# A change to a kernel

A Trainium2 kernel in raw Bass. Each change is traced through the code before it is run; then its result is given, and at the end why.

## The inputs

From the reference program:

~~~python
D_MODEL = 1024
BATCH = 1
SEQ = 1024
DEPTH = 1
CHUNK = 64
Q_BLOCK = 128
SGU_CHUNK = 128
HEAD_DIM = 64
D_ATTN = D_MODEL // 2
N_ATTN_HEADS = D_ATTN // HEAD_DIM
D_SGU = D_MODEL // 2
SGU_GROUP_DIM = 64
N_SGU_GROUPS = D_SGU // SGU_GROUP_DIM
D_MIX = D_ATTN + D_SGU
D_IN = 3 * D_ATTN + N_ATTN_HEADS + 2 * D_SGU
D_FF = -(-8 * D_MODEL // (3 * 256)) * 256
EPS = 1e-6
CTX_LEN = 256
GRID_W = 64
N_HEADS = 16
N_KV_HEADS = 4
GROUP = N_HEADS // N_KV_HEADS
HEAD_DIM_2 = D_MODEL // N_HEADS
ATTN_WIDTH = N_HEADS * HEAD_DIM_2
KV_WIDTH = N_KV_HEADS * HEAD_DIM_2
WINDOW = 128
ROPE_BASE = 10000.0
CONV_WIDTH = D_MODEL
CONV_SIZE = 3
N_EXPERTS = 16
EXPERT_FF = D_MODEL
CAPACITY_FACTOR = 2
N_MOD = 6
IN_WIDTH = ATTN_WIDTH + 2 * KV_WIDTH + 3 * CONV_WIDTH + 2 * D_MODEL
NEG_INF = -1e30
_drawn_inputs = setup_inputs
def setup_inputs(seed=0):
    out = dict(first_inputs(seed))
    for name, value in second_inputs(seed + 1).items():
        if name != "x":
            out[name + "_2"] = value
    return out
def setup_inputs(seed=0):
    import zlib
    import numpy as np
    out = dict(_drawn_inputs(seed))
    spreads = {}
    factors = {'sgu_ln_g': 4.874,
     'sgu_ln_b': 8.0,
     'ctx_2': 20.699,
     'b_mod_2': 3.038,
     'norm1_g_2': 7.39,
     'attn_sink_2': 8.0,
     'norm2_g_2': 51.621,
     'final_norm_g_2': 7.518,
     'c_ctx_2': 5.181,
     'w_proj_attn_2': 3.121}
    for name, (base, spread) in spreads.items():
        noise = np.random.default_rng([zlib.crc32(name.encode()), seed]).standard_normal(out[name].shape)
        drawn = base * np.exp(spread * noise) if base else spread * noise
        out[name] = jnp.asarray(drawn.astype(out[name].dtype))
    for name, factor in factors.items():
        out[name] = (out[name] * factor).astype(out[name].dtype)
    return out
~~~

## The kernel

This version passes the check below. Parts that the changes do not touch are left out, as marked.

~~~python
from contextlib import ExitStack
import numpy as np
import concourse.bass as bass
from concourse import mybir
F32 = mybir.dt.float32
F32R = mybir.dt.float32r
U32 = mybir.dt.uint32
ALU = mybir.AluOpType
ACT = mybir.ActivationFunctionType
AX = mybir.AxisListType
KB = 256
EPS = 1e-6
# ... lines 13 to 15 left out
AR0 = 48
SHARED = {
    "pe_once": "f_acc vec_turned kc_acc ws_turned sg_acc top_turned top_reversed tn_turned pc_acc",
    "act_once": "act_in kc_out_a ws_out_a sink_exp rows_out",
    "dve_once": "setup_bs setup_vec gate gate_c kc_out_v ws_masked ws_out_v zb_clear rows_sum rows_gain "
                "st_sum_v softmax lg_raw lg_shifted lc_out wr_gain sh2_spread a2_cols top top_idf top_taken chosen idx_out "
# ... lines 22 to 28 left out
    "scaled_p": "at_scaled_p xt1_diff_p",
    "high": "x_high at_high zu_high xn2_high h_high md_high tn_high o2_high y_high m2_high xe_high hb_high",
    "low": "x_low at_low zu_low xn2_low h_low o2_low y_low m2_low hb_low xe_low md_low tn_low",
    "s_acc": "s1_acc s2_acc", "s_max": "s1_max s2_max", "s_exp": "s1_exp s2_exp",
    "p_turned": "p1_turned p2_turned", "p_out_a": "p1_out_a p2_out_a", "p_out_v": "p1_out_v p2_out_v",
# ... lines 34 to 42 stand in the diff
    "load0": "x_in0 h_in0 q_in0", "load10": "cs_in ws_in wd_in2 k_in", "mod0": "mod_raw0 wd_in3 y_back0", "mod1": "mod_raw1 wd_in4 y_back1", "ln_dma": "ln_in wd_in5 grow_in",
    "xast0": "xa_st0 dn_add_T0 rope_st0", "xast1": "xa_st1 dn_add_Tb rope_st1", "xast2": "xa_st2 dn_add_Tc rope_st2",
    "xhst0": "xh_st0 dn_add_S0 x2n_st0", "xhst1": "xh_st1 dn_add_Sb x2n_st1", "xhst2": "xh_st2 dn_add_Sc",
    "w_raw0": "w_raw0 rest_in", "w_raw1": "w_raw1 aside1", "x_dma": "wd_in6", "y_dma": "wd_in7", "st0": "y_st0 h_st0 pc_st0", "st1": "y_st1 h_st1 pc_st1",
    "gl0": "gl0 ct_in1", "gl1": "gl1 ct_in2",
# ... lines 48 to 63 left out
    def then_inc(self, sem, by):
        return self
class Engine:
    def __init__(self, name, e, marks):
        self.name, self.e, self.marks, self.seen = name, e, marks, {}
        self.turn, self.freed, self.kept = 0, [None] * 8, ()
    def did(self, name, *key):
        return self._counted(name, key, 1)
# ... lines 72 to 80 left out
    def wait_ge(self, name, *key):
        m = self.marks
        if self.e is None:
            return
        value = m.value[(name, *key)] if key or name[-1] != "~" else m.counted(name)
        sem = m.sem(name)
        if self.seen.get(sem.name, 0) < value:
            self.e.wait_ge(sem, value)
            self.seen[sem.name] = value
    def bank(self, *freed_by):
        while self.turn % 8 in self.kept:
            self.turn += 1
        b = self.turn % 8
        self.turn += 1
        self.take(b, *freed_by)
        return b
# ... lines 97 to 100 left out
    def matmul(self, o, l, r, first, last, **k):
        return Unsent() if self.e is None else self.e.matmul(o, l, r, start=first, stop=last, **k)
    def transpose(self, o, i, ident):
        return Unsent() if self.e is None else self.e.transpose(o, i, ident)
    def activation(self, o, i, fn, **k):
        return Unsent() if self.e is None else self.e.activation(o, i, fn, **k)
    def tensor_tensor(self, o, a, b, op):
        return Unsent() if self.e is None else self.e.tensor_tensor(o, a, b, op)
# ... lines 109 to 111 left out
        return Unsent() if self.e is None else self.e.scalar_tensor_tensor(out=o, in0=a, scalar=s, in1=b, op0=op0, op1=op1, **k)
# ... lines 113 to 116 left out
    def tensor_copy(self, o, i):
        return Unsent() if self.e is None else self.e.tensor_copy(o, i)
# ... lines 119 to 122 left out
    def memset(self, o, v):
        return Unsent() if self.e is None else self.e.memset(o, v)
    def iota(self, o, **k):
        return Unsent() if self.e is None else self.e.iota(o, allow_small_or_imprecise_dtypes=True, **k)
    def affine_select(self, **k):
        return Unsent() if self.e is None else self.e.affine_select(**k)
# ... lines 129 to 143 left out
        return Unsent() if self.e is None else self.e.dma_start(o, i, accum_op=ALU.add)
# ... lines 145 to 152 left out
def cols(ap, n):
    return ap.unsqueeze(2).to_broadcast([ap.shape[0], ap.shape[1], n])
def wrows(w, c0, n, k0=0, nk=8):
    return w[k0 * 128:(k0 + nk) * 128, c0:c0 + n].rearrange("(k p) n -> p k n", p=128)
def tile128(i):
    return slice(i * 128, (i + 1) * 128)
def half512(h):
    return slice(h * 512, (h + 1) * 512)
# ... lines 161 to 166 left out
):
    ctx = ExitStack()
    with ctx:
        def sb(name, shape, dt=F32):
            return ctx.enter_context(nc.sbuf_tensor(name, shape, dt))
# ... lines 172 to 182 left out
        base = -(-nc.sbuf_base // 32) * 32
        sb("M", [128, int(SLAB * KB)])
        pieces = {}
        def piece(kb, n, dt):
            at_ = (int(kb * KB), n, dt)
            if at_ not in pieces:
                assert at_[0] + n <= SLAB * KB, (kb, n)
                pieces[at_] = nc.alloc_sbuf_tensor_at(f"m{len(pieces)}", [128, n], dt, offset=base + 4 * at_[0])
            return pieces[at_][:]
# ... lines 192 to 206 stand in the diff
        def rr(kb, *dims):
            return shaped(piece(AR0 + kb, int(np.prod(dims)), F32R), dims)
        sil = [ar(152, 512), ar(154, 512)]
        V_MIX, V_OUT, V_FFN, V_C, V_CC, V_CW = 0, 8, 16, 24, 32, 40
# ... lines 211 to 218 left out
        def rows4(w, c0, k0, nk=4, gain=None):
            WT.append(([(whole, wrows(w, c0, 512, k0, nk))], nk, 512, None if gain is None else gain + k0))
        def pair(wa, ca, cb_, gain=None):
# ... lines 222 to 226 left out
        pair(wi, 0, 512, V_MIX)
# ... lines 228 to 230 left out
        for c0 in (128, 256, 384):
            W_QK.append(len(WT))
            pair(wi, c0, 512 + c0, V_MIX)
# ... lines 234 to 242 left out
        for c in range(22):
            pair(w_gate_up[0], c * 128, 2816 + c * 128)
# ... lines 245 to 251 left out
        for kind, j in ST:
# ... lines 253 to 261 left out
            elif kind == "u":
                pair(w2, 1536 + j * 128, 3584 + j * 128)
# ... lines 264 to 279 left out
        def w_raw(n):
            _, nk, cols_, _ = WT[n]
            return piece(8 * (n % 2), 2048, F32)[:, 0:nk * cols_].rearrange("p (k n) -> p k n", n=cols_)
        def w_split(n):
            _, nk, cols_, _ = WT[n]
            kb = 16 + 16 * (n % 2) if n < W_O2 + 2 else AR0 + 88 + 16 * (n - W_O2 - 2)
            s, lo = piece(kb, 4096, F32R), 2048 if nk * cols_ > 1024 else 1024
# ... lines 287 to 293 left out
        def w_high(act, n, k0=0, k1=8):
# ... lines 295 to 310 left out
        def w_low(dve, n, k0=0, k1=8):
# ... lines 312 to 328 left out
        bank_of = {}
        def feat_group(pe, n, mt, h, rhs, sem, key, freed_by, ready=None):
            H, L = w_split(n)
            b = pe.bank(*freed_by)
# ... lines 333 to 342 left out
        def tok_group(pe, n, i, k0, nk, K, lhs, sem, key, freed_by, wk0=0):
# ... lines 344 to 351 left out
        def ps(sem, *key):
            return PS[:, bank_of.get((sem, *key), 0), :]
        def turn4(pe, src, k0, m, sem, key, freed_by):
            b = pe.bank(*freed_by)
# ... lines 356 to 361 left out
        ssq, ssum, rs8 = sm(8, 2), sm(8), sm(8)
        one, bfc = sm(1), sm(1)
# ... lines 364 to 375 left out
        def sums4(dve, h0, two, ss=None, sq=None):
            ss, sq = ssum if ss is None else ss, ssq if sq is None else sq
            s4 = slice(h0, h0 + 4)
# ... lines 379 to 390 left out
        st6, mv, zr = sm(6), sm(16), sm(8)
# ... lines 392 to 403 left out
        def setup_pool(pool):
            pool.memset(ident, 0.0).then_inc(*pool.did("pool_order~"))
            pool.wait_ge("pool_order~")
            pool.affine_select(out=ident, in_=ident, compare_op=ALU.not_equal, fill=1.0, base=0,
                               pattern=[[-1, 128]], channel_multiplier=1).then_inc(*pool.did("masks", "ident"))
            pool.memset(negm, 0.0).then_inc(*pool.did("pool_order~"))
            pool.wait_ge("pool_order~")
            pool.affine_select(out=negm, in_=negm, compare_op=ALU.is_ge, fill=NEG, base=0,
                               pattern=[[-1, 128]], channel_multiplier=1).then_inc(*pool.did("masks", "negm"))
            pool.memset(one, 1.0).then_inc(*pool.did("masks", "one"))
        def setup_act(act):
# ... lines 415 to 422 left out
            act.wait_ge("masks", "one")
            act.activation(tab, one, ACT.Sqrt).then_inc(*act.did("act_table"))
# ... lines 425 to 502 left out
        def setup_pe(pe):
            pe.wait_ge("masks", "ident")
# ... lines 505 to 512 left out
            b = pe.bank(*q1_out(0))
# ... lines 514 to 572 left out
        def in_pe(pe):
# ... lines 574 to 580 left out
            pe.turn = 0
# ... lines 582 to 593 left out
        def in_dve(dve):
# ... lines 595 to 605 left out
            dve.wait_ge("masks", "one")
# ... lines 607 to 619 left out
        nms, rsum = sm(2, 16), sm(2, 16)
        rinv = sm(16)
        nm1, rsum1, rinv1 = sm(4, 2), sm(2, 4, 2), sm(8)
# ... lines 623 to 639 left out
        def qk1(pe, s):
# ... lines 641 to 647 left out
            for c0 in range(0, n, 512):
                wd = min(512, n - c0)
                for a in range(2):
                    hp = slice(64 * a, 64 * a + 64)
                    t = pe.matmul(PS[:, score_banks1(s, a)[c0 // 512], 0:wd], q[hp, tile128(i)], k[hp, c0:c0 + wd], True, True,
                                  skip_group_check=True)
            t.then_inc(*pe.did("s1_acc", s))
        def turn1(pe, s, c):
            p, i, n = step1(s)
            f, m = chunks1(s)[c]
            b = 4 + pe.turn % 2
            pe.turn += 1
# ... lines 660 to 667 left out
        def values1(pe, s):
# ... lines 669 to 675 left out
            for k in range(i + 1):
                for a in range(2):
                    t = pe.matmul(PS[64 * a:64 * a + 64, 7, tile128(i % 4)], v1[:, k, (2 * p + a) * 64:(2 * p + a + 1) * 64],
                                  PT1[:, a * (i + 1) + k, :], k == 0, k == i, skip_group_check=True)
            t.then_inc(*pe.did("o1_acc", s))
        def turn_o1(pe, g):
            b = 4 + pe.turn % 2
# ... lines 683 to 812 left out
        def attn1_pool(pool):
            for s in range(NS1):
# ... lines 815 to 818 left out
                else:
                    pool.wait_ge(f"cb_in{p % 2}", p)
                    pool.wait_ge("masks", "negm")
# ... lines 822 to 1168 left out
        def mod_sum_pe(pe, n):
            b = pe.bank("mod_row", *MOD_PAIRS[n][1])
            pe.wait_ge("masks", "one")
# ... lines 1172 to 1525 left out
        def down_pe(pe):
            for P in DN_ORDER:
                added = P in ("P2", "P3")
                for t in range(11):
# ... lines 1530 to 1532 left out
                    for i in range(4):
# ... lines 1534 to 1536 left out
                        mm3(pe, PS[:, b, :], (ah[:, tile128(i)], al[:, tile128(i)]), (bh, bl), t == 0 and not added, t == 10,
                            **(dict(skip_group_check=True) if added else {})).then_inc(*pe.did("dn_acc", n, i))
# ... lines 1539 to 2352 left out
        def second_act(act):
# ... lines 2354 to 2422 left out
            act.activation(tab, one, ACT.Exp).then_inc(*act.did("act_table"))
# ... lines 2424 to 2556 left out
        sinkr, esk, nsink = sm(16), sm(16), sm(16)
        S2 = [[ar(32 + 5 * i + 2.5 * a, 640) for a in range(2)] for i in range(3)] + [[ar(54.5, 640), ar(61, 640)]]
        PT2 = [piece(24 + 16 * a, 2048, F32).rearrange("p (k n) -> p k n", n=512) for a in range(2)]
        PT5 = piece(4, 1024, F32).rearrange("p (a n) -> p a n", n=512)
# ... lines 2561 to 2635 left out
        def qk2(pe, s):
# ... lines 2637 to 2641 left out
            for x, (a, b, lo, hi) in enumerate(QK_PIECES):
                hi = min(hi, n)
                if lo < hi:
                    hp = slice(64 * a, 64 * a + 64)
# ... lines 2646 to 2648 left out
                    t = pe.matmul(scores2(s + b, a, lo, hi), q2_of(i)[hp, 4 * pr + j + b, :], keys, True, True, skip_group_check=True)
# ... lines 2650 to 2652 left out
        def turn_bank(pe):
            pe.turn += 1
            return 5 if pe.turn % 2 else 7
# ... lines 2656 to 2670 left out
        def values2(pe, g):
# ... lines 2672 to 2677 left out
            for n, j in enumerate(ks):
                for a in range(2):
                    vs = slice((2 * pr + a) * 64, (2 * pr + a + 1) * 64)
                    val = vc[:, int(j[1]), vs] if isinstance(j, str) else v2[:, j, vs]
                    rows = PT2[a][:, n, :] if n < 4 else PT5[:, a, :]
                    t = pe.matmul(PS[64 * a:64 * a + 64, 7, :], val, rows, n == 0, n == len(ks) - 1, skip_group_check=True)
# ... lines 2684 to 2704 left out
        def mix_pe(pe):
# ... lines 2706 to 2714 left out
            for s in range(0, NS2, 2):
# ... lines 2716 to 2719 left out
                if s % 4 == 0:
                    pe.turn = 0
# ... lines 2722 to 2733 left out
            pe.turn = 0
            sums2(pe, 15)
            pe.turn = 0
# ... lines 2737 to 2758 left out
        def sink_exp(act, g):
            hs = slice(8 * (g % 2), 8 * (g % 2) + 8)
# ... lines 2761 to 2809 left out
        def sink_arg(dve, g):
            i, hs = g // 2, slice(8 * (g % 2), 8 * (g % 2) + 8)
            dve.wait_ge("s2_max", 4 * g + 3, 1)
            dve.tensor_tensor(esk[:, hs], sinkr[:, hs], nms[:, i % 2, hs], ALU.add).then_inc(*dve.did("sink_arg", g))
        def row_sums2(dve, g):
            i, hs = g // 2, slice(8 * (g % 2), 8 * (g % 2) + 8)
# ... lines 2816 to 2866 left out
        def mix_masks(pool):
            pool.wait_ge("st_acc", LAST, "P2")
            pool.memset(amask, 0.0).then_inc(*pool.did("pool_order~"))
            pool.memset(amask0, 0.0).then_inc(*pool.did("pool_order~"))
            pool.wait_ge("pool_order~")
            pool.affine_select(out=amask[:, 256:384], in_=amask[:, 256:384], compare_op=ALU.is_ge, fill=NEG, base=0,
                               pattern=[[1, 128]], channel_multiplier=-1).then_inc(*pool.did("amask", 0))
            pool.affine_select(out=amask[:, 512:640], in_=amask[:, 512:640], compare_op=ALU.is_ge, fill=NEG, base=0,
                               pattern=[[-1, 128]], channel_multiplier=1).then_inc(*pool.did("amask", 1))
            pool.affine_select(out=amask0[:, 384:512], in_=amask0[:, 384:512], compare_op=ALU.is_ge, fill=NEG, base=0,
                               pattern=[[-1, 128]], channel_multiplier=1).then_inc(*pool.did("amask", 2))
        def mix_pool(pool):
            for s in range(NS2):
# ... lines 2880 to 2882 left out
                if s % 4 == 3:
                    g = s // 4
                    hs = slice(8 * (g % 2), 8 * (g % 2) + 8)
# ... lines 2886 to 2992 left out
                pool.dma_start(a2raw[0:8, a, :], rows_dram[0, 1024 * c:1024 * c + 1024].rearrange("(k p) -> k p", p=128)).then_inc(
                    *pool.landed("grows_in"))
            for i in range(NT):
                residual_store(pool, i)
# ... lines 2997 to 3008 stand in the diff
        tab = sm(1)
# ... lines 3010 to 3040 stand in the diff
            n = 128 * (i + 1)
            own = slice(n - 128, n)
            dve.wait_ge("row_turned", i)
            dve.wait_ge(*softmax_of(i))
            dve.wait_ge("masks", "tri")
            if i > 1:
                dve.wait_ge("rank_over", i - 1)
            dve.wait_ge("dve_order~")
            dve.scalar_tensor_tensor(compared[:, 0:n], ranked[:, 0:n], first_column(i), one.to_broadcast([128, n]), ALU.is_ge,
                                     ALU.mult, accum_out=n_ge[:, i:i + 1]).then_inc(*dve.did("rank_compared", i))
            dve.scalar_tensor_tensor(same, ranked[:, own], first_column(i), tri, ALU.is_equal, ALU.mult,
                                     accum_out=n_eq[:, i:i + 1]).then_inc(*dve.did("dve_order~"))
            dve.wait_ge("rank_compared", i)
            dve.wait_ge("dve_order~")
            dve.scalar_tensor_tensor(rank[:, i:i + 1], n_ge[:, i:i + 1], float(128 * (7 - i)), n_eq[:, i:i + 1], ALU.add,
                                     ALU.subtract).then_inc(*dve.did("rank_own", i))
        def rank_tally(dve, i):
            dve.wait_ge("rank_over", i)
            dve.wait_ge("rank_own", i)
            if i > 1:
                dve.wait_ge("ranked", i - 1)
            dve.tensor_tensor(rank[:, 0:i], rank[:, 0:i], ps("rank_over", i)[:, 0:i], ALU.subtract).then_inc(*dve.did("ranked", i))
        def aff_of(i):
            return aff2[:, i % 4, 16 * (i // 4):16 * (i // 4) + 16]
        def m2lhs(k, i):
            return m2h[:, k, tile128(i)], m2l[:, k, tile128(i)]
        def x3T_out(i, k0):
            return ("x3T_out_a" if k0 else "x3T_out_v", i, k0)
        def x2_tile_load(sp, i):
# ... lines 3070 to 3073 left out
            else:
                sp.wait_ge("hx2", i - 4)
                sp.wait_ge("x3_turned", i - 4, 4)
# ... lines 3077 to 3083 left out
        def out2_part(pe, i, c, k0, k1):
            if k0 == 0:
                bank_of["o2p_acc", i, c] = pe.bank("x3_gated", i, c)
# ... lines 3087 to 3094 left out
        def out2_pe(pe):
            pe.turn = 0
            for _ in range(2):
                pe.bank("rank_slots")
            pe.kept = (R_BANK, R_BANK + 1)
            b = pe.bank("a2_cols")
            bank_of["a2_turned",] = b
# ... lines 3102 to 3104 left out
            t.then_inc(*pe.did("a2_turned"))
            for what, *part in ROUTE:
                i, *part = part or (0,)
                if what == "out":
                    out2_part(pe, i, *part)
                elif what == "shift":
                    b = pe.bank("lc_out")
                    bank_of["lc_acc",] = b
                    pe.wait_ge("sh2_spread")
                    pe.wait_ge("wr_in")
                    for k in range(8):
                        t = pe.matmul(PS[:, b, 0:16], sh2b[:, k, :], wr[:, k, :], k == 0, k == 7)
                    t.then_inc(*pe.did("lc_acc"))
                elif what == "turn":
                    k0 = part[0]
                    pe.wait_ge("x3_half~", i, k0 // 4)
                    turn4(pe, x3b[i % 4], k0, 4, "x3_turned", (i, k0), x3T_out(i, k0))
# ... lines 3122 to 3136 stand in the diff
                        pe.wait_ge("rank_own", i - 1)
                    pe.transpose(PS[:, R_BANK + i // 4, tile128(i % 4)], column, ident).then_inc(*pe.did("row_turned", i))
                elif what == "tally":
                    b = pe.bank("ranked", i)
                    bank_of["rank_over", i] = b
                    pe.wait_ge("masks", "one_b")
                    pe.wait_ge("rank_compared", i)
                    for j in range(i):
                        t = pe.matmul(PS[:, b, j:j + 1], compared[:, tile128(j)], one_b, True, True)
                    t.then_inc(*pe.did("rank_over", i))
                elif what == "pair":
                    if i == 0:
                        b = pe.bank("top_found", 0)
                        bank_of["aff_turned",] = b
# ... lines 3151 to 3153 left out
                    pe.transpose(PS[0:32, bank_of["aff_turned",], tile128(i)], aff2[:, i, :], ident).then_inc(*pe.did("aff_turned", i))
        def out2_act(act):
# ... lines 3156 to 3158 left out
            for what, *part in ROUTE:
                i, *part = part or (0,)
                if what == "out" and part[2] == 8:
                    c = part[0]
                    act.wait_ge("x3_half~", i, c)
                    square(act, x3b[i % 4][:, half512(c)], q3[:, i, c:c + 1], "x3", i, c, junk=junk)
                elif what == "norm":
                    act.wait_ge("mean", "x3", i)
                    act.activation(s3[:, i:i + 1], s3[:, i:i + 1], ACT.Sqrt).then_inc(*act.did("root", "x3", i))
                    if i == 7:
                        act.wait_ge("masks", "one")
                        act.activation(tab, one, ACT.Exp).then_inc(*act.did("act_table"))
                        act.wait_ge("rstd", "x3", 7)
                        act.wait_ge(f"xh_st{7 % 3}", 4)
                        act.activation(xt3[7 % 3], x3b[7 % 4], ACT.Copy, scale=r3[:, 7:8]).then_inc(*act.did("x3_scaled"))
# ... lines 3174 to 3181 stand in the diff
                    if i == 7:
                        act.wait_ge("softmax_scale")
                        act.wait_ge("row_turned", 6)
                        act.activation(column, first_column(7).to_broadcast([128, 128]), ACT.Copy, scale=e3[:, 7:8]).then_inc(
                            *act.did("last_column"))
                        act.wait_ge("last_column")
                        act.activation(aff_of(7), aff_of(7), ACT.Copy, scale=e3[:, 7:8]).then_inc(*act.did("last_softmax"))
                    if i == 6:
                        act.wait_ge("masks", "one")
                        act.activation(tab, one, ACT.Sqrt).then_inc(*act.did("act_table"))
                elif what == "row":
                    act.wait_ge(*softmax_of(i))
                    act.activation(token[:, i, 1:2], first_column(i), ACT.Copy).then_inc(*act.did("rank_value", i))
        def out2_dve(dve):
            w_low(dve, W_O2 + 1)
            w_low(dve, W_O2 + 2)
            w_low(dve, W_O2 + 3)
            dve.wait_ge("grows_in")
            dve.wait_ge("a2_turned")
            dve.tensor_copy(a2cols, ps("a2_turned")[:, 0:16].rearrange("p (a k) -> p a k", k=8)).then_inc(*dve.did("a2_cols"))
            dve.wait_ge("a2_cols")
# ... lines 3203 to 3209 stand in the diff
                    c = part[0]
                    xs = x3b[i % 4][:, half512(c)]
                    dve.wait_ge("o2p_acc", i, c)
                    dve.wait_ge("x3_half~")
                    dve.tensor_tensor(gated, ps("o2p_acc", i, c), g1row[:, half512(c)], ALU.mult).then_inc(*dve.did("x3_gated", i, c))
                    dve.wait_ge("x3_gated", i, c)
                    dve.wait_ge(f"x_in{i % 4}", "x2", i)
                    dve.tensor_tensor(xs, xs, gated, ALU.add).then_inc(*dve.did("x3_half~", i, c))
                elif what == "norm":
# ... lines 3219 to 3226 left out
                    if i == 2:
                        dve.wait_ge("lc_acc")
# ... lines 3229 to 3232 left out
                    dve.tensor_tensor(xt3[i % 3], xt3[i % 3], sh2row, ALU.add).then_inc(*dve.did("hx2", i))
                elif what == "shift":
                    dve.wait_ge("lc_acc")
                    dve.tensor_copy(lc, ps("lc_acc")[:, 0:16]).then_inc(*dve.did("lc_out"))
# ... lines 3237 to 3244 stand in the diff
                    dve.wait_ge("rstd", "x3", i)
                    dve.wait_ge("lc_out")
                    dve.scalar_tensor_tensor(aff_of(i), p, r3[:, i:i + 1], lc, ALU.mult, ALU.add).then_inc(*dve.did("lg_raw", i))
                    dve.wait_ge("lg_raw", i)
# ... lines 3249 to 3251 left out
                    dve.wait_ge("lg_exp", i)
                    dve.reciprocal(e, e).then_inc(*dve.did("softmax_scale" if i == 7 else "dve_order~"))
# ... lines 3254 to 3258 left out
                    if i:
                        dve.wait_ge("row_turned", i - 1)
                    dve.tensor_copy(column, first_column(i).to_broadcast([128, 128])).then_inc(*dve.did("rank_column", i))
                elif what == "rank":
                    rank_count(dve, i)
                elif what == "tally":
                    rank_tally(dve, i)
# ... lines 3266 to 3271 stand in the diff
                               pattern=[[1, 128]], channel_multiplier=1).then_inc(*pool.did("masks", "jrev"))
            pool.memset(one_b, 1.0).then_inc(*pool.did("masks", "one_b"))
            pool.memset(tri, 1.0).then_inc(*pool.did("pool_order~"))
            pool.wait_ge("pool_order~")
            pool.affine_select(out=tri, in_=tri, compare_op=ALU.is_ge, fill=0.0, base=0,
                               pattern=[[1, 128]], channel_multiplier=-1).then_inc(*pool.did("masks", "tri"))
            pool.iota(token[:, :, 0], pattern=[[128, 8]], base=0, channel_multiplier=1).then_inc(*pool.did("masks", "token"))
            for i in range(NT):
                pool.wait_ge("x3_half~", i, 1)
                pool.dma_start(xa_dram[tile128(i), :], x3b[i % 4]).then_inc(*pool.landed(f"xa_st{i % 4}", i))
                if i == 6:
                    pool.wait_ge("lg_acc", 6)
                    pool.iota(slot_no, pattern=[[1, 128]], base=0, channel_multiplier=0).then_inc(*pool.did("masks", "slot"))
                if i == 7:
                    v = xt3[7 % 3]
                    pool.wait_ge("x3_scaled")
                    pool.wait_ge("grows_in")
                    pool.tensor_tensor(v, v, A2row, ALU.mult).then_inc(*pool.did("pool_order~"))
                    pool.wait_ge("pool_order~")
                    pool.tensor_tensor(v, v, sh2row, ALU.add).then_inc(*pool.did("hx2_last"))
                    pool.wait_ge("hx2_last")
                else:
                    pool.wait_ge("hx2", i)
# ... lines 3295 to 3313 left out
        e_places = [0, 8] + [AR0 + 8 * j for j in range(6)] + [AR0 + 140, AR0 + 104, AR0 + 128]
        e_names = ["w_raw0", "w_raw1"] + [f"e_raw{j}" for j in range(2, NR)]
        e_split_places = [32, 16, AR0 + 48, AR0 + 88]
        def e_raw(n):
            return piece(e_places[n % NR], 2048, F32).rearrange("p (k n) -> p k n", n=1024)
        def e_split(n):
            s = piece(e_split_places[n % 4], 4096, F32R)
# ... lines 3321 to 3324 left out
        def e_load(sp, n):
# ... lines 3326 to 3335 left out
            elif n == 8:
                for s_ in range(3):
                    sp.wait_ge(f"xh_st{s_}")
                sp.wait_ge("x3_turned", 7, 4)
            elif n == 10:
                sp.wait_ge("x3_scaled")
# ... lines 3342 to 3369 left out
        def keep_busy(pe, n):
            b = pe.bank()
            for _ in range(n):
                pe.matmul(PS[:, b, 0:128], ident, ident, True, True)
        def router_pe(pe):
            keep_busy(pe, 3)
            b = pe.bank("idx_half", "taken")
            bank_of["rank_out",] = b
            pe.wait_ge("masks", "token")
            pe.wait_ge("rank_value", 7)
            for i in range(NT):
                pe.wait_ge("rank_slots", i)
                t = pe.matmul(PS[:, b, 0:2], one_hot[:, i, :], token[:, i, :], i == 0, i == NT - 1)
            t.then_inc(*pe.did("rank_out"))
            pe.kept = (bank_of["aff_turned",],)
            keep_busy(pe, 14)
        def top_turn_pe(pe):
            pe.kept = ()
            b = pe.bank("top_copied")
            bank_of["top_turned",] = b
            pe.wait_ge("top_number")
            pe.transpose(PS[:, b, 0:32], vals[0:32], ident[0:32, 0:32])
            pe.transpose(PS[:, b, 32:64], idf[0:32], ident[0:32, 0:32]).then_inc(*pe.did("top_turned"))
        def top_reverse_pe(pe):
            b = pe.bank("idx_out")
            bank_of["top_reversed",] = b
            pe.wait_ge("top_copied")
            pe.wait_ge("masks", "jrev")
            pe.matmul(PS[:, b, 0:64], jrev, vT, True, True).then_inc(*pe.did("top_reversed"))
# ... lines 3399 to 3403 left out
        left = (affT, ar(136, 512), ar(138, 512))
        def top8(rows, r_):
            return rows[0:32, 8 * r_:8 * r_ + 8]
        def top_src(r_):
            return left[(r_ - 1) % 3][0:32] if r_ else ps("aff_turned")[0:32, :]
# ... lines 3409 to 3422 left out
        def first_list(dve):
            dve.wait_ge("masks", "slot")
            dve.wait_ge("xa_st0", 4)
            dve.wait_ge("x3_turned", 4, 4)
            dve.wait_ge("ranked", 7)
            for i in range(NT):
                dve.tensor_scalar(one_hot[:, i, :], slot_no, rank[:, i:i + 1], None, ALU.is_equal).then_inc(*dve.did("rank_slots", i))
            dve.wait_ge("aff_turned", 3)
            dve.wait_ge("xh_st0", 6)
            top_round(dve, 0)
            dve.wait_ge("rank_out")
            found, value = ps("rank_out")[:, 0:1], ps("rank_out")[:, 1:2]
# ... lines 3435 to 3438 left out
            dve.tensor_copy(gate0, value).then_inc(*dve.did("idx_half", "taken"))
        def router_dve(dve):
# ... lines 3441 to 3452 left out
            dve.wait_ge("top_copied")
# ... lines 3454 to 3478 left out
        LAST_PART = [slice(0, 512), slice(512, 768), slice(768, 1024)]
        def expert_product(pe, n, lhs, what, e, freed_by):
            banks = [pe.bank(freed_by, e, c) for c in range(3 if (what, e) == ("down", 15) else 2)]
# ... lines 3482 to 3509 left out
        def first_product(pe, n, b, kg, c):
            pe.wait_ge(e_names[n % NR], "e", n)
            pe.wait_ge("xe_raw", kg // 2 * 4)
# ... lines 3513 to 3564 left out
        def turn_x_act(act, e):
            if e == 0:
                act.wait_ge("xa_st1", 5)
                act.wait_ge("x3_turned", 5, 4)
                act.wait_ge("hx2", 5)
                for k0 in (0, 4):
                    act.wait_ge("xe_turned", 0, k0)
                    act.activation(xef[:, k0:k0 + 4, :], turned("xe_turned", 0, k0), ACT.Copy).then_inc(*act.did("xe_raw", k0))
# ... lines 3573 to 3582 left out
        def moe_act(act):
            for what, e, n in moe_order:
# ... lines 3585 to 3595 left out
                elif (what, e) == ("up", 15):
                    act.wait_ge("eg_out", 15, 1)
                    act.wait_ge("masks", "one")
                    act.activation(tab, one, ACT.Sqrt).then_inc(*act.did("act_table"))
# ... lines 3600 to 3630 left out
                elif what == "turn_h":
                    if e == 0:
                        act.wait_ge("top_found", 15)
                        act.activation(idf[0:32], idx[0:32].bitcast(U32), ACT.Copy).then_inc(*act.did("top_number"))
                    hb_round(act, e, 0)
                    if e == 0:
                        act.wait_ge("top_turned")
                        act.activation(vT, ps("top_turned")[:, 0:64], ACT.Copy).then_inc(*act.did("top_copied"))
# ... lines 3639 to 3710 left out
                              ALU.subtract).then_inc(*dve.did("hb_low", e, k0))
        def gather(pool, e):
            if e:
                pool.wait_ge("xe_turned", e - 1, 4)
            pool.indirect_dma_start(xg, None, xh_dram,
                                    bass.IndirectOffsetOnAxis(ap=idxT[:, e:e + 1].bitcast(U32), axis=0)).then_inc(
                *pool.landed("xg_in", e))
        def moe_pool(pool):
            for s_ in range(4):
                pool.wait_ge(f"xa_st{s_}")
            for s_ in range(3):
                pool.wait_ge(f"xh_st{s_}")
            for c, sem in ((0, ("xg_half",)), (1, ("xg_in", 0))):
                pool.wait_ge("idx_half", c)
                pool.indirect_dma_start(xg[:, half512(c)], None, xh_dram.rearrange("r (a n) -> (r a) n", n=512),
                                        bass.IndirectOffsetOnAxis(ap=idx_half[:, c:c + 1].bitcast(U32), axis=0)).then_inc(
# ... lines 3727 to 3744 left out
        rows, ssr, rsr = xg, sm(3), sm(1)
# ... lines 3746 to 3924 left out
def _rope_tables():
    n = np.arange(1024)
    inv = (np.float32(10000.0) ** (-np.arange(16, dtype=np.float32) / np.float32(16))).astype(np.float32)
    row = (n // 64).astype(np.float32)[:, None] * inv[None, :]
    col = (n % 64).astype(np.float32)[:, None] * inv[None, :]
    ang = np.concatenate([row, row, col, col], axis=1).T
# ... lines 3931 to 3952 left out
~~~

## The check

Each version is built for the chip and then run in the instruction-level simulator with its race detector on. The run must end, and the outputs must be finite and agree with the reference within bounds. A version can fail by a data race, a semaphore race, a deadlock, NaN or inf, wrong values, a read of memory that it has not written, or a refusal by the build. The simulator fills memory that was never written with NaN and refuses most reads of bytes that still belong to an earlier tile.

## Change 1, to the kernel above

~~~diff
--- before.py
+++ after.py
@@ -34,9 +34,9 @@
     "o_acc": "o1_acc o2_acc", "o_out": "o1_out o2_out",
     "out_a": "q1_out_a v1_out_a v2_out_a dn_s1 dn_neg st_s1 st_c11 g_out",
     "out_v": "q1_out_v v1_out_v v2_out_v f_out tn_diff_v",
-    "pe_route": "a2_turned lg_acc lc_acc x3_turned aff_turned row_turned rank_over rank_out",
-    "act_route": "lg_exp act_table x3T_out_a x3_scaled rank_value last_column last_softmax xe_raw top_number top_copied",
-    "dve_route": "hx2 x3T_out_v x3_gated x3_half~ rank_column softmax_scale rank_slots rank_compared rank_own ranked",
+    "pe_route": "a2_turned lt_acc lg_acc lc_acc x3_turned aff_turned row_turned rank_over rank_out",
+    "act_route": "lt_out lg_exp act_table x3T_out_a x3_scaled rank_value last_column last_softmax xe_raw top_number top_copied",
+    "dve_route": "lt_taken hx2 x3T_out_v x3_gated x3_half~ rank_column softmax_scale rank_slots rank_compared rank_own ranked",
     "load1": "x_in1 e_raw2 h_in1 q_in1", "load2": "x_in2 e_raw3 h_in2 q_in2", "load3": "x_in3 e_raw4 h_in3 q_in3", "load4": "x_in4 e_raw5 h_in4 q_in4",
     "load5": "x_in5 e_raw6 h_in5 q_in5", "load6": "x_in6 e_raw7 h_in6 q_in6", "load7": "x_in7 e_raw8 h_in7 q_in7",
     "load8": "cb_in0 e_raw9 wd_in0 xr_in0", "load9": "cb_in1 e_raw10 wd_in1 xr_in1",
@@ -192,15 +192,14 @@
         ident = sb("ident", [128, 128])[:]
         vecT = sb("vecT", [128, 64])[:]
         bsT = sb("bsT", [128, 8])[:]
-        tri = sb("tri", [128, 128])[:]
-        small = sb("small", [128, 568])
+        small = sb("small", [128, 520])
         PS = ctx.enter_context(nc.psum_tensor("PS", [128, 8, 512], F32))
         taken = [0]
         def sm(*dims):
             n = int(np.prod(dims))
             v = small[:, taken[0]:taken[0] + n]
             taken[0] += n
-            assert taken[0] <= 568, taken
+            assert taken[0] <= 520, taken
             return shaped(v, dims)
         def ar(kb, *dims):
             return shaped(piece(AR0 + kb, int(np.prod(dims)), F32), dims)
@@ -2997,12 +2996,13 @@
         x3b = [ar(120 + 4 * j, 1024) for j in range(4)]
         xt3 = [ar(136 + 4 * j, 1024) for j in range(3)]
         x3T = [ar(68 + 4 * j, 8, 128) for j in range(2)]
-        wr, aff2, wr2, affT, jrev = ar(148, 8, 16), ar(148.5, 4, 32), ar(149, 8, 16), ar(149.5, 512), ar(151.5, 128)
+        wr, aff2, wr2, affT, jrev = ar(148, 8, 16), ar(148.5, 4, 32), ar(89, 8, 32), ar(149.5, 512), ar(151.5, 128)
         a2cols, lc, sh2b, a2raw = sm(2, 8), sm(16), ar(144, 8, 128), sil[0][:, 0:256].rearrange("p (a n) -> p a n", n=128)
         vals, idx, idf, vT = ar(148, 128), ar(149, 128), ar(148.5, 128), ar(136, 64)
         gated, junk = sil
         q3, s3, r3 = ssq, ssum, rs8
         l3, e3 = sm(8), sm(8)
+        picked = sm(16)
         pause = sm(1)
         idx_first, idx_half = sm(1), sm(2)
         gates, idxT, sel, diff = sm(16), sm(16), sm(16), sm(16)
@@ -3010,31 +3010,35 @@
         ROUTE = [("out", 0, 0, 0, 4), ("out", 1, 0, 0, 4), ("out", 2, 0, 0, 4), ("out", 0, 0, 4, 8), ("out", 1, 0, 4, 8),
                  ("out", 2, 0, 4, 8), ("shift",), ("out", 0, 1, 0, 8), ("norm", 0),
                  ("out", 1, 1, 0, 8), ("turn", 0, 0), ("turn", 0, 4), ("norm", 1),
-                 ("out", 2, 1, 0, 8), ("route", 0, 0, 8), ("turn", 1, 0), ("turn", 1, 4), ("norm", 2), ("choose", 0),
-                 ("out", 3, 0, 0, 8), ("route", 1, 0, 8), ("turn", 2, 0), ("turn", 2, 4), ("row", 0), ("rank", 0), ("choose", 1),
-                 ("out", 3, 1, 0, 8), ("route", 2, 0, 8), ("row", 1), ("rank", 1), ("norm", 3), ("choose", 2),
-                 ("out", 4, 0, 0, 8), ("tally", 1), ("turn", 3, 0), ("turn", 3, 4), ("row", 2), ("rank", 2),
-                 ("out", 4, 1, 0, 8), ("tally", 2), ("route", 3, 0, 8), ("norm", 4), ("choose", 3),
-                 ("out", 5, 0, 0, 8), ("turn", 4, 0), ("turn", 4, 4), ("row", 3), ("rank", 3),
-                 ("out", 5, 1, 0, 8), ("tally", 3), ("route", 4, 0, 8), ("norm", 5), ("choose", 4),
-                 ("out", 6, 0, 0, 8), ("turn", 5, 0), ("turn", 5, 4), ("pair", 0), ("row", 4), ("rank", 4),
-                 ("out", 6, 1, 0, 8), ("tally", 4), ("route", 5, 0, 8), ("norm", 6), ("choose", 5),
-                 ("out", 7, 0, 0, 8), ("turn", 6, 0), ("turn", 6, 4), ("pair", 1), ("row", 5), ("rank", 5),
-                 ("out", 7, 1, 0, 4), ("tally", 5), ("route", 6, 0, 8), ("turn", 7, 0), ("choose", 6), ("out", 7, 1, 4, 8),
-                 ("row", 6), ("pair", 2), ("route", 7, 0, 4), ("turn", 7, 4), ("norm", 7), ("rank", 6), ("route", 7, 4, 8),
-                 ("choose", 7), ("tally", 6), ("row", 7), ("pair", 3), ("rank", 7), ("tally", 7)]
+                 ("out", 2, 1, 0, 8), ("route", 0, 0, 8), ("turn", 1, 0), ("turn", 1, 4), ("norm", 2),
+                 ("out", 3, 0, 0, 8), ("pick", 0), ("choose", 0), ("route", 1, 0, 8), ("turn", 2, 0), ("turn", 2, 4),
+                 ("out", 3, 1, 0, 8), ("row", 0), ("rank", 0), ("pick", 1), ("choose", 1), ("route", 2, 0, 8), ("norm", 3),
+                 ("out", 4, 0, 0, 8), ("row", 1), ("rank", 1), ("pick", 2), ("choose", 2), ("turn", 3, 0), ("turn", 3, 4),
+                 ("out", 4, 1, 0, 8), ("tally", 1), ("row", 2), ("rank", 2), ("route", 3, 0, 8), ("norm", 4),
+                 ("out", 5, 0, 0, 8), ("tally", 2), ("pick", 3), ("choose", 3), ("turn", 4, 0), ("turn", 4, 4),
+                 ("out", 5, 1, 0, 8), ("row", 3), ("rank", 3), ("route", 4, 0, 8), ("norm", 5),
+                 ("out", 6, 0, 0, 8), ("tally", 3), ("pick", 4), ("choose", 4), ("turn", 5, 0), ("turn", 5, 4),
+                 ("out", 6, 1, 0, 8), ("row", 4), ("rank", 4), ("route", 5, 0, 8), ("norm", 6), ("pair", 0),
+                 ("out", 7, 0, 0, 8), ("tally", 4), ("pick", 5), ("choose", 5), ("turn", 6, 0), ("turn", 6, 4),
+                 ("out", 7, 1, 0, 3), ("row", 5), ("rank", 5), ("route", 6, 0, 8), ("out", 7, 1, 3, 4), ("pick", 6),
+                 ("turn", 7, 0), ("choose", 6), ("out", 7, 1, 4, 8), ("tally", 5), ("row", 6), ("pair", 1), ("pair", 2),
+                 ("route", 7, 0, 4), ("turn", 7, 4), ("norm", 7), ("rank", 6), ("route", 7, 4, 8), ("pick", 7), ("choose", 7),
+                 ("tally", 6), ("row", 7), ("pair", 3), ("rank", 7), ("tally", 7)]
         R_BANK = 0
         ranked = PS[:, R_BANK:R_BANK + 2, :].rearrange("p a n -> p (a n)")
         column = ar(148, 128)
-        compared = piece(AR0 + 149.5, 1024, mybir.dt.bfloat16)
+        compared = piece(AR0 + 92, 1024, mybir.dt.bfloat16)
+        lgT, tri = ar(88, 128), ar(90, 128)
         slot_no, one_hot = ar(70, 128), ar(120, 8, 128)
         token = sm(8, 2)
-        same = sm(64).bitcast(mybir.dt.bfloat16)
+        same = piece(AR0 + 94, 128, mybir.dt.bfloat16)
         n_ge, n_eq, rank = sm(8), sm(8), sm(8)
         one_b = sm(1).bitcast(mybir.dt.bfloat16)[:, 0:1]
         idx0, gate0 = sm(1), sm(1)
         def first_column(i):
             return aff_of(i)[:, 0:1]
+        def partial_taken(i):
+            return ("lt_out", i) if i < 7 else ("lt_taken",)
         def softmax_of(i):
             return ("softmax", i) if i < 7 else ("last_softmax",)
         def rank_count(dve, i):
@@ -3122,15 +3126,22 @@
                 elif what == "route":
                     k0, k1 = part
                     if k0 == 0:
-                        bank_of["lg_acc", i] = pe.bank("lg_raw", i)
+                        bank_of["lt_acc", i] = pe.bank(*partial_taken(i))
                     pe.wait_ge("wr_gain")
                     pe.wait_ge(*x3T_out(i, 0))
                     if k1 == 8:
                         pe.wait_ge(*x3T_out(i, 4))
                     for k in range(k0, k1):
-                        t = pe.matmul(ps("lg_acc", i)[:, 0:16], x3T[i % 2][:, k, :], wr2[:, k, :], k == 0, k == 7)
+                        part4 = slice(32 * (k % 4), 32 * (k % 4) + 32)
+                        t = pe.matmul(ps("lt_acc", i)[part4, 0:128], wr2[:, k, :], x3T[i % 2][:, k, :], k < 4, k > 3,
+                                      skip_group_check=True)
                     if k1 == 8:
-                        t.then_inc(*pe.did("lg_acc", i))
+                        t.then_inc(*pe.did("lt_acc", i))
+                elif what == "pick":
+                    bank_of["lg_acc", i] = pe.bank("lg_raw", i)
+                    pe.wait_ge("masks", "picked")
+                    pe.wait_ge(*partial_taken(i))
+                    pe.matmul(ps("lg_acc", i)[:, 0:16], lgT, picked, True, True).then_inc(*pe.did("lg_acc", i))
                 elif what == "row":
                     pe.wait_ge(*(("rank_column", i) if i < 7 else ("last_column",)))
                     if i:
@@ -3174,8 +3185,13 @@
                 elif what == "turn" and part[0] == 4:
                     act.wait_ge("x3_turned", i, 4)
                     if i >= 2:
-                        act.wait_ge("lg_acc", i - 2)
+                        act.wait_ge("lt_acc", i - 2)
                     act.activation(x3T[i % 2][:, 4:8, :], turned("x3_turned", i, 4), ACT.Copy).then_inc(*act.did("x3T_out_a", i, 4))
+                elif what == "route" and part[1] == 8 and i < 7:
+                    act.wait_ge("lt_acc", i)
+                    if i:
+                        act.wait_ge("lg_acc", i - 1)
+                    act.activation(lgT, ps("lt_acc", i)[:, 0:128], ACT.Copy).then_inc(*act.did("lt_out", i))
                 elif what == "choose":
                     act.wait_ge("lg_shifted", i)
                     act.activation(aff_of(i), aff_of(i), ACT.Exp, accum_out=e3[:, i:i + 1]).then_inc(*act.did("lg_exp", i))
@@ -3203,7 +3219,8 @@
             dve.wait_ge("p_acc", 15)
             dve.tensor_copy(sh2b, cols(a2cols[:, 1, :], 128)).then_inc(*dve.did("sh2_spread"))
             dve.wait_ge("wr_in")
-            dve.tensor_tensor(wr2, wr, cols(a2cols[:, 0, :], 16), ALU.mult).then_inc(*dve.did("wr_gain"))
+            dve.wait_ge("masks", "wr2")
+            dve.tensor_tensor(wr2[:, :, 0:16], wr, cols(a2cols[:, 0, :], 16), ALU.mult).then_inc(*dve.did("wr_gain"))
             for what, *part in ROUTE:
                 i, *part = part or (0,)
                 if what == "out" and part[2] == 8:
@@ -3237,8 +3254,12 @@
                 elif what == "turn" and part[0] == 0:
                     dve.wait_ge("x3_turned", i, 0)
                     if i >= 2:
-                        dve.wait_ge("lg_acc", i - 2)
+                        dve.wait_ge("lt_acc", i - 2)
                     dve.tensor_copy(x3T[i % 2][:, 0:4, :], turned("x3_turned", i, 0)).then_inc(*dve.did("x3T_out_v", i, 0))
+                elif what == "pick" and i == 7:
+                    dve.wait_ge("lt_acc", 7)
+                    dve.wait_ge("lg_acc", 6)
+                    dve.tensor_copy(lgT, ps("lt_acc", 7)[:, 0:128]).then_inc(*dve.did("lt_taken"))
                 elif what == "choose":
                     p, l, e = ps("lg_acc", i)[:, 0:16], l3[:, i:i + 1], e3[:, i:i + 1]
                     dve.wait_ge("lg_acc", i)
@@ -3266,6 +3287,13 @@
         def out2_pool(pool):
             pool.wait_ge("p_acc", 15)
             pool.dma_start(wr, w_router_2[0].rearrange("(k p) n -> p k n", p=128)).then_inc(*pool.landed("wr_in"))
+            pool.memset(wr2, 0.0).then_inc(*pool.did("masks", "wr2"))
+            pool.memset(picked, 0.0).then_inc(*pool.did("pool_order~"))
+            for g in range(4):
+                pool.wait_ge("pool_order~")
+                t = pool.affine_select(out=picked, in_=picked, compare_op=ALU.not_equal, fill=1.0, base=-32 * g,
+                                       pattern=[[-1, 16]], channel_multiplier=1)
+                t.then_inc(*(pool.did("masks", "picked") if g == 3 else pool.did("pool_order~")))
             pool.memset(jrev, 0.0).then_inc(*pool.did("pool_order~"))
             pool.wait_ge("pool_order~")
             pool.affine_select(out=jrev, in_=jrev, compare_op=ALU.not_equal, fill=1.0, base=-127,
~~~

### Trace

1. The hunks, in order.
- SHARED: `lt_acc`, `lt_out` and `lt_taken` join the PE, ACT and DVE route semaphores.
- Allocation: the separate `tri` buffer goes, and `small` shrinks from 568 to 520 floats.
- Buffers: `wr2` moves from `ar(149, 8, 16)` to `ar(89, 8, 32)`, and `picked = sm(16)` is new.
- ROUTE is reordered with "pick" entries. `out 7 1` is now cut as 0-3, 3-4, 4-8.
- `compared` moves to `AR0 + 92`. `lgT` is at `ar(88, 128)`, `tri` at `ar(90, 128)`, `same` at `AR0 + 94`. `partial_taken` is new.
- PE: route becomes eight column-tiled matmuls into 32-partition groups of a bank, and pick multiplies `lgT` by `picked`.
- ACT: the `x3T` waits change to `lt_acc`, and a copy to `lgT` appears for i < 7.
- DVE: a `masks wr2` wait, a narrower `wr2` write, the changed `x3T` wait and a `lgT` copy at i = 7.
- Pool: memsets of `wr2` and `picked`, and four `affine_select`s.

2. Does `small` still fit? `same` was 64 floats of it and leaves, while `picked` adds 16. The need falls by 48, and 568 - 48 = 520. The new limit equals the old one less the same 48, so the assertion holds if it held before.

3. Is the new logits product right? For k = 0..3 the output partitions are 0-31, 32-63, 64-95, 96-127, each with start set. For k = 4..7 they repeat without start. The Trainium skill's PSUM page says a start clears bits per bank and quadrant, so the four groups in one bank do not clear each other. Stationary `wr2[:, k, :]` has 32 columns and moving `x3T` has 128, giving [32, 128]. Columns 16-31 of `wr2` are zeros from the Pool memset, so rows 16-31 of each group are finite zeros. `picked` is 1 where p - 32g - j = 0 for j in 0..15, so `lgT.T @ picked` sums the four partials. The arithmetic closes.

4. Who orders `lgT`? ACT writes it after `lt_acc i` and, for i > 0, `lg_acc i-1`. PE pick i waits `lt_out i`. At i = 7 DVE waits `lt_acc 7` and `lg_acc 6`, then increments `lt_taken`, on which pick 7 waits. For `x3T[i % 2]`, turn 2 waits `lt_acc 0`, the last reader of that slot. Both hand-overs hold.

5. Is `picked` built safely on Pool? Memset, then a `pool_order~` wait ahead of each of the four selects, the last incrementing `masks picked`. `wr2` has its own `masks wr2` mark, and DVE waits on it. That chain is ordered between these two engines.

6. What else lives at the new places? A piece at kb starts at kb * 256 floats. From AR0: `lgT` takes 88 to 88.5, `wr2` 89 to 90 (256 floats), `tri` 90 to 90.5, `compared` 92 to 94 (1024 bf16 = 2048 bytes), `same` 94 to 94.25. Against this stands `w_split`:
`kb = 16 + 16 * (n % 2) if n < W_O2 + 2 else AR0 + 88 + 16 * (n - W_O2 - 2)`
`s, lo = piece(kb, 4096, F32R), 2048 if nk * cols_ > 1024 else 1024`.
For n = W_O2 + 2 the piece is 4096 floats, AR0+88 to AR0+104. For n = W_O2 + 3 it is AR0+104 to AR0+120, where `x3b` begins.

7. Is that piece full and live in this phase? The output weight is 1024 by 1024, which is 8192 floats per partition, and `out2_dve` names `W_O2 + 1`, `+ 2` and `+ 3`. Four tiles of 2048 floats cover it; a fifth would fall onto `x3b`. So `lo` = 2048. The return lines of `w_split` are left out, but with two halves of 2048 in 4096 floats there is no gap: one part is AR0+88 to 96, the other 96 to 104. All the new buffers sit in the first half. Read as [4, 512], `wr2` covers row k = 0, columns 256-511, `tri` row 1, columns 0-127, and `compared` row 2 entirely.

8. When is it read? The c = 1 parts need W_O2+2 and W_O2+3. The printed schedule reads them from `("out", 0, 1, 0, 8)` to `("out", 7, 1, 4, 8)`; k 0..3, including the new cut 3-4, falls in the tile at AR0+88 under the natural tile order. `out2_part`'s matmul lines are left out, but either c = 1 tile order leaves both tiles in use near the end. The old places (`sb("tri")`, 149, 149.5 and `small`) touched none of this.

9. Does anything order the new writers against it? Pool waits `p_acc 15`, starts the `wr` load, then does `pool.memset(wr2, 0.0)`. It has no wait on a PE output group. It goes on to `pool.memset(tri, 1.0)` and the select, with only `pool_order~` waits between. PE reads the W_O2+2 halves in the out parts for tiles 0..7. The printed waits on the Pool side name neither the end of these reads nor the split. DVE's `w_low(dve, W_O2 + 2)` is at the head of `out2_dve` and ACT forms the high half; their bodies are left out, yet Pool waits on neither. PE's first printed wait on the chain behind `masks wr2` is `wr_gain` at route 0, after `("out", 0, 1, 0, 8)`. So the `wr2` memset and that PE read are unordered, and so are the `tri` memset and the first c = 1 reads. The skill's overview states that engines run in parallel and synchronise only through semaphores.

10. Would the values survive even if timing were kind? No. ACT writes `lgT` after route 0 into row 0, columns 0-127 of the weight tile, and c = 1 parts for tiles 3..7 read it later. On a chip `x3` would be finite and wrong. This fault lies behind the race.

11. Bank rotation: after pair 0 the bank of `aff_turned` waits for `top_found 0`, so a later return to it could stall. Lines 3151 to 3153 are left out, and whether they add it to `pe.kept` cannot be seen. No weight is put on it.

12. Weighing: the clobbered W_O2+2 split is present on every schedule. The unordered Pool writes of `wr2` and `tri` over bytes that PE reads come first under a race detector, ahead of the fault from `lgT` and `compared`. The forecast is a data race in SBUF at AR0+88 to AR0+96.

Verdict before the run: it fails with a data race (chance of passing: 6 in 100).

### Result

The version failed with a data race.

~~~text
RaceCondition: Single-core race (core 0)
WRITE(m206_255) without proper synchronization with prior op WRITE(m168_217) which is Pool instruction #443, but this WRITE is only synchronized with Pool instructions through #426.
Prior Instruction I-2334 :  PL Memset out=[dt.float32@m168_217_set:[[256, 128], [1, 256]]] mode=Const constant=0  update:S[s_masks]++1
Current Instruction I-5430 : ACT Activation wait:S[s_w_raw0]>=1312 out=[dt.float32r@m206_255_set:[[4096, 128], [1, 2048]]] in=[dt.float32@m99_148_set:[[2048, 128], [1, 2048]], 0, 1, 0] func=ActivationFunctionType.Copy  update:S[s_w_high]++1
~~~

## Trying a fix

Steps 6 and 9 found this fault. Pool's Memset I-2334 clears `wr2` (m168_217, 256 floats). ACT's I-5430 writes the high half, 2048 of 4096 floats, of the split m206_255 over it. The buffers at AR0+88 to 94.25 need other homes; an added wait cannot free these bytes.

~~~diff
--- before.py
+++ after.py
@@ -193,4 +193,5 @@
         vecT = sb("vecT", [128, 64])[:]
         bsT = sb("bsT", [128, 8])[:]
+        tri = sb("tri", [128, 128])[:]
         small = sb("small", [128, 520])
         PS = ctx.enter_context(nc.psum_tensor("PS", [128, 8, 512], F32))
@@ -2997,5 +2998,5 @@
         xt3 = [ar(136 + 4 * j, 1024) for j in range(3)]
         x3T = [ar(68 + 4 * j, 8, 128) for j in range(2)]
-        wr, aff2, wr2, affT, jrev = ar(148, 8, 16), ar(148.5, 4, 32), ar(89, 8, 32), ar(149.5, 512), ar(151.5, 128)
+        wr, aff2, wr2, affT, jrev = ar(148, 8, 16), ar(148.5, 4, 32), ar(149, 8, 32), ar(149.5, 512), ar(151.5, 128)
         a2cols, lc, sh2b, a2raw = sm(2, 8), sm(16), ar(144, 8, 128), sil[0][:, 0:256].rearrange("p (a n) -> p a n", n=128)
         vals, idx, idf, vT = ar(148, 128), ar(149, 128), ar(148.5, 128), ar(136, 64)
@@ -3028,9 +3029,8 @@
         ranked = PS[:, R_BANK:R_BANK + 2, :].rearrange("p a n -> p (a n)")
         column = ar(148, 128)
-        compared = piece(AR0 + 92, 1024, mybir.dt.bfloat16)
-        lgT, tri = ar(88, 128), ar(90, 128)
+        compared = piece(AR0 + 150, 1024, mybir.dt.bfloat16)
+        lgT = column
         slot_no, one_hot = ar(70, 128), ar(120, 8, 128)
         token = sm(8, 2)
-        same = piece(AR0 + 94, 128, mybir.dt.bfloat16)
         n_ge, n_eq, rank = sm(8), sm(8), sm(8)
         one_b = sm(1).bitcast(mybir.dt.bfloat16)[:, 0:1]
@@ -3053,7 +3053,7 @@
             dve.scalar_tensor_tensor(compared[:, 0:n], ranked[:, 0:n], first_column(i), one.to_broadcast([128, n]), ALU.is_ge,
                                      ALU.mult, accum_out=n_ge[:, i:i + 1]).then_inc(*dve.did("rank_compared", i))
-            dve.scalar_tensor_tensor(same, ranked[:, own], first_column(i), tri, ALU.is_equal, ALU.mult,
+            dve.wait_ge("rank_compared", i)
+            dve.scalar_tensor_tensor(compared[:, own], ranked[:, own], first_column(i), tri, ALU.is_equal, ALU.mult,
                                      accum_out=n_eq[:, i:i + 1]).then_inc(*dve.did("dve_order~"))
-            dve.wait_ge("rank_compared", i)
             dve.wait_ge("dve_order~")
             dve.scalar_tensor_tensor(rank[:, i:i + 1], n_ge[:, i:i + 1], float(128 * (7 - i)), n_eq[:, i:i + 1], ALU.add,
@@ -3192,4 +3192,5 @@
                     if i:
                         act.wait_ge("lg_acc", i - 1)
+                        act.wait_ge("row_turned", i - 1)
                     act.activation(lgT, ps("lt_acc", i)[:, 0:128], ACT.Copy).then_inc(*act.did("lt_out", i))
                 elif what == "choose":
@@ -3260,4 +3261,5 @@
                     dve.wait_ge("lt_acc", 7)
                     dve.wait_ge("lg_acc", 6)
+                    dve.wait_ge("row_turned", 6)
                     dve.tensor_copy(lgT, ps("lt_acc", 7)[:, 0:128]).then_inc(*dve.did("lt_taken"))
                 elif what == "choose":
@@ -3295,8 +3297,4 @@
                                        pattern=[[-1, 16]], channel_multiplier=1)
                 t.then_inc(*(pool.did("masks", "picked") if g == 3 else pool.did("pool_order~")))
-            pool.memset(jrev, 0.0).then_inc(*pool.did("pool_order~"))
-            pool.wait_ge("pool_order~")
-            pool.affine_select(out=jrev, in_=jrev, compare_op=ALU.not_equal, fill=1.0, base=-127,
-                               pattern=[[1, 128]], channel_multiplier=1).then_inc(*pool.did("masks", "jrev"))
             pool.memset(one_b, 1.0).then_inc(*pool.did("masks", "one_b"))
             pool.memset(tri, 1.0).then_inc(*pool.did("pool_order~"))
@@ -3745,4 +3743,9 @@
                 *pool.landed("xg_in", e))
         def moe_pool(pool):
+            pool.wait_ge("ranked", 7)
+            pool.memset(jrev, 0.0).then_inc(*pool.did("pool_order~"))
+            pool.wait_ge("pool_order~")
+            pool.affine_select(out=jrev, in_=jrev, compare_op=ALU.not_equal, fill=1.0, base=-127,
+                               pattern=[[1, 128]], channel_multiplier=1).then_inc(*pool.did("masks", "jrev"))
             for s_ in range(4):
                 pool.wait_ge(f"xa_st{s_}")
~~~

No buffer of the change stays in the split. `wr2` and `compared` fill AR0+149 to 152, and `jrev` is built after `ranked 7`. `lgT` shares `column`, since row i precedes pick i+1. The equality output takes the own tile, which no tally reads. `tri` plus `small` need 648 floats, under the former 696. Left-out users of AR0+149 to 152 and waits inside unseen lines are the main risk; the schedule shows no cycle. Chance of passing: 70 in 100.

The patched version passed the check.

The run confirms that no reported fault remains once the buffers leave the split; the patched version was not run on a chip. It cures the fault. It gives up `tri`'s move into the slab and some overlap: the copy into `lgT` also waits for `row_turned`, the equality pass waits for `rank_compared`, and `jrev` waits for `ranked 7`. No hunk was tested alone. That the ACT write is the tile's high half rests partly on left-out lines.

## Why change 1 failed

The rule comes from the message and the Trainium skill's overview: engines are ordered only by semaphores, and Pool's wait for `p_acc 15` covers no later use of the weight tile. Before the change `wr2` and `compared` lay at 149 and 149.5, `tri` had its own buffer and `same` lay in `small`, all outside the split. A chip would be harmed: two engines write the same bytes unordered, and `lgT`, `tri` and `compared` lie in the same half.

The trace in hindsight. The forecast was right. Steps 6 and 9 decided it. Step 12 is false in its pair: "unordered Pool writes of `wr2` and `tri` over bytes that PE reads come first". The reported pair is the Pool memset and an ACT write; step 9 had mentioned ACT's high half only in passing. Step 9 is also false where it calls `wr_gain` at route 0 PE's first printed wait behind `masks wr2`: turn 0 waits `x3_half~ 0 0` earlier, and DVE increments that after its `masks wr2` wait. `("out", 0, 1, 0, 8)` still comes before both, so the step's conclusion does not depend on it. Steps 7 and 8 rested on left-out lines for the tile's layout and its c = 1 readers. The result supports the 2048-float half at stride 4096, but not which columns it holds. The second fault of step 10, `lgT` over live weights, was never reached by a run; the patched version does not have it, since `lgT = column`. Step 11's bank doubt did not show as a stall in the patched version, whose pass leaves the bank order of the change as it was.

To carry over. When buffers move to fixed offsets in a shared slab, compute their ranges against every offset formula that is live in that phase, including the writes that fill a weight tile as well as its reads. Where bytes are reused by another engine after their last use, require a semaphore wait, direct or through a chain of waits, that orders every earlier access by the first engine before the new write; where both contents are live at once, give one of them another place.
